# A change to a kernel

A Trainium2 kernel in raw Bass. Each change is traced through the code before it is run; then its result is given, and at the end why.

## The inputs

From the reference program:

~~~python
D_MODEL = 1024
BATCH = 1
SEQ = 256
DEPTH = 1
CHUNK = 64
Q_BLOCK = 2 * CHUNK
SB_HEADS = 8
SB_HEAD_DIM = 64
SB_WIDTH = SB_HEADS * SB_HEAD_DIM
SSM_GROUP = 16
SSM_WIDTH = 512
SSM_GROUPS = SSM_WIDTH // SSM_GROUP
SSM_STATE = 64
PLE_DIM = 256
N_EXPERTS = 32
TOP_K = 4
D_FF = D_MODEL
SWIGLU_LIMIT = 7.0
SWIGLU_ALPHA = 1.702
MOE_BLOCK = 256
EPS = 1e-6
IN_COLS = 3 * SB_WIDTH + SSM_WIDTH + 2 * D_MODEL
kernel_name = "hybrid_stickbreak_s5_moe_ple"
_drawn_inputs = setup_inputs
def setup_inputs(seed: int = 0) -> dict:
    key = jax.random.key(seed)
    ks = iter(jax.random.split(key, 40))
    f32 = jnp.float32
    L = DEPTH
    def nrm(shape, scale):
        return jax.random.normal(next(ks), shape, f32) * scale
    def gain(shape):
        return 1.0 + 0.05 * jax.random.normal(next(ks), shape, f32)
    n_idx = jnp.arange(SSM_STATE, dtype=f32)
    return {
        "x": nrm((BATCH, SEQ, D_MODEL), 1.0),
        "p": nrm((DEPTH, BATCH, SEQ, PLE_DIM), 1.0),
        "g_mix": gain((L, D_MODEL)),
        "w_in": nrm((L, D_MODEL, IN_COLS), D_MODEL ** -0.5),
        "g_q": gain((L, SB_HEAD_DIM)),
        "g_k": gain((L, SB_HEAD_DIM)),
        "w_attn_branch": nrm((L, SB_WIDTH, D_MODEL), SB_WIDTH ** -0.5),
        "a_re": -0.5 + nrm((L, SSM_GROUPS, SSM_STATE), 0.01),
        "a_im": math.pi * n_idx + nrm((L, SSM_GROUPS, SSM_STATE), 0.01),
        "log_dt": jax.random.uniform(next(ks), (L, SSM_GROUPS), f32,
                                     math.log(1e-3), math.log(1e-1)),
        "b_re": nrm((L, SSM_GROUPS, SSM_STATE, SSM_GROUP), (2 * SSM_GROUP) ** -0.5),
        "b_im": nrm((L, SSM_GROUPS, SSM_STATE, SSM_GROUP), (2 * SSM_GROUP) ** -0.5),
        "c_re": nrm((L, SSM_GROUPS, SSM_GROUP, SSM_STATE), (2 * SSM_STATE) ** -0.5),
        "c_im": nrm((L, SSM_GROUPS, SSM_GROUP, SSM_STATE), (2 * SSM_STATE) ** -0.5),
        "d_skip": gain((L, SSM_WIDTH)),
        "w_glu": nrm((L, SSM_WIDTH, 2 * D_MODEL), SSM_WIDTH ** -0.5),
        "b_glu": nrm((L, 2 * D_MODEL), 0.01),
        "w_out": nrm((L, D_MODEL, D_MODEL), D_MODEL ** -0.5),
        "g_ffn": gain((L, D_MODEL)),
        "w_router": nrm((L, D_MODEL, N_EXPERTS), D_MODEL ** -0.5),
        "b_router": nrm((L, N_EXPERTS), 0.01),
        "w_up": nrm((L, N_EXPERTS, D_MODEL, 2 * D_FF), D_MODEL ** -0.5),
        "b_up": nrm((L, N_EXPERTS, 2 * D_FF), 0.01),
        "w_down": nrm((L, N_EXPERTS, D_FF, D_MODEL), D_FF ** -0.5),
        "b_down": nrm((L, N_EXPERTS, D_MODEL), 0.01),
        "g_ple_gate": gain((L, D_MODEL)),
        "w_ple_gate": nrm((L, D_MODEL, D_MODEL), D_MODEL ** -0.5),
        "w_ple_proj": nrm((L, PLE_DIM, D_MODEL), PLE_DIM ** -0.5),
        "g_ple_post": gain((L, D_MODEL)),
    }
def setup_inputs(seed=0):
    import zlib
    import numpy as np
    out = dict(_drawn_inputs(seed))
    spreads = {}
    factors = {'g_q': 2.717,
     'g_k': 3.195,
     'a_re': 8.0,
     'b_re': 3.043,
     'b_im': 3.704,
     'b_glu': 5.382,
     'b_up': 8.0,
     'b_down': 8.0,
     'g_ple_gate': 6.874}
    for name, (base, spread) in spreads.items():
        noise = np.random.default_rng([zlib.crc32(name.encode()), seed]).standard_normal(out[name].shape)
        drawn = base * np.exp(spread * noise) if base else spread * noise
        out[name] = __import__('jax').numpy.asarray(drawn.astype(out[name].dtype))
    for name, factor in factors.items():
        out[name] = (out[name] * factor).astype(out[name].dtype)
    return out
~~~

## The kernel

This version passes the check below. Parts that the changes do not touch are left out, as marked.

~~~python
from contextlib import ExitStack
import concourse.bass as bass
from concourse import mybir
P = 128
HALF = P // 2
BANK = 512
NBANKS = 8
F32 = mybir.dt.float32
BF16 = mybir.dt.bfloat16
I32 = mybir.dt.int32
ALU = mybir.AluOpType
ACT = mybir.ActivationFunctionType
AX = mybir.AxisListType.X
EPS = 1e-6
# ... lines 15 to 26 left out
CAP = 64
EARLY_GATES = 1
# ... lines 29 to 40 left out
def order_of_banks():
    def x(blk):
        return [f"x{4 * blk + j}" for j in range(4)]
    jobs = ["ht0", "ht1", "gm", "rs0", "ht2", "ht3", "rs1", "par", "q0", "q1", "par2", "k0", "k1", "v0", "qt0", "qt1", "kt0", "kt1", "v1"]
    jobs += ["bt0", "bt1", "ct0", "ct1", "u0", "z0", "z1", "u1", "z2", "z3", "z4", "z5", "o0", "g0", "z6", "z7", "o1"]
# ... lines 46 to 52 stand in the diff
                 w_glu, b_glu, w_out, g_ffn, w_router, b_router, w_up, b_up, w_down, b_down,
                 g_ple_gate, w_ple_gate, w_ple_proj, g_ple_post, out):
    _, SEQ, D = x.shape
    PLE = p.shape[3]
# ... lines 57 to 59 left out
    E = w_router.shape[2]
    F = w_down.shape[2]
    DH = g_q.shape[1]
    H = w_attn.shape[1] // DH
    TB = SEQ // P
    DT = D // P
    WT = W // P
# ... lines 67 to 69 left out
    BANKS = order_of_banks()
    with ExitStack() as ctx:
        def sem(name):
            return ctx.enter_context(nc.semaphore(name))
        def sb(name, cols, dt=F32):
            return ctx.enter_context(nc.sbuf_tensor(name, [P, cols], dt))
        PLACES, PLACE = 9, 4096
        ring = sb("ring", PLACES * PLACE)
        arena = sb("arena", 14848)
        ident = sb("ident", P)
# ... lines 80 to 87 left out
        bank = [ctx.enter_context(nc.psum_tensor(f"bank{i}", [P, BANK], F32)) for i in range(NBANKS)]
        def area(at, *dims):
            n = 1
            for d in dims:
                n *= d
            ap = ring[:, at:at + n] if at < PLACES * PLACE else arena[:, at - PLACES * PLACE:at - PLACES * PLACE + n]
            if len(dims) == 2:
                return ap.rearrange("p (a b) -> p a b", a=dims[0])
            if len(dims) == 3:
                return ap.rearrange("p (a b c) -> p a b c", a=dims[0], b=dims[1])
            return ap
        def spread(ap, n):
            return ap.unsqueeze(2).broadcast_to([ap.shape[0], ap.shape[1], n])
        A_TC, A_Q, A_K, A_QT, A_KT, A_X, A_HT, A_V, A_UT, A_OT, A_GY, A_GATE, A_BT, A_CT = (
# ... lines 102 to 114 left out
        GATE = area(A_GATE, 2 * DT, SEQ)
# ... lines 116 to 118 left out
        SOFT = area(A_Q, 4, 384)
# ... lines 120 to 128 left out
        B_BAR = area(A_GATE + 1024, 2, TILES, 2 * GC)
        C_RAW = area(A_GATE + 2048, 2, WT, N)
        C_MASK = area(A_GATE + 2560, 2, WT, P)
        S5 = area(A_GATE + 3584, 32, TILES)
        PR = area(A_OT, P)
        LDT = area(A_OT + 128, 2)
        SZ = area(A_X, 4, SEQ)
# ... lines 136 to 142 stand in the diff
        ACTT = area(A_V + 3072, WT, P)
        Y = area(A_V + 2048, 512)
        WSEL = area(A_V + 3584, TB, P)
        WSELT = area(A_V + 3840, TB, P)
        BUP = area(A_V, 512)
        BUP_IN = area(A_V + 2048, 2 * 512)
        ACTS = area(A_V + 2048, 3, 512)
        SELF = area(A_BT + 2048, CAP)
        PLEV = area(A_X, TB, D)
        GPOST = area(A_BT, D)
        PIN = area(A_BT + 1024, TB, PLE)
        PT_IN = area(A_BT + 1024, PLE // P, SEQ)
        BDOWN = area(A_BT + 1536, 512)
# ... lines 156 to 164 left out
        WR = area(R0 + 612, DT, E)
# ... lines 166 to 173 left out
        P_DSKIP, P_BGLU, P_GQ, P_GK = 0, 4, 20, 21
# ... lines 175 to 178 left out
        SSQ = small[:, 112:120]
# ... lines 180 to 193 left out
        TABLE = small[:, 284:285]
# ... lines 195 to 198 left out
        ONES = small[:, 448:576]
        full = [sem(f"full{i}") for i in range(NBANKS)]
        free = [sem(f"free{i}") for i in range(NBANKS)]
        arrived = [sem(f"arrived{i}") for i in range(PLACES)]
# ... lines 203 to 209 stand in the diff
                 "pg_sig fin_set stored dve_step act_step pool_step").split()
        S = {n: sem(n) for n in names}
        moe_names = ("sel_set wsel_set pick_set wt_full wt_set gx_full xs_set up_g up_u g_set sig_set act_set at_full "
                     "at_set y_full y_set sc_full sc_add dve_step").split()
        M = {n: sem("e_" + n) for n in moe_names}
        W_ORDER = [("in", i) for i in range(8)] + [("attn", 0)] + [("glu", 0), ("glu", 1)] + [("out", 0), ("out", 1)]
        EARLY = (7, 2, 3, 4, 5, 6)
# ... lines 217 to 226 stand in the diff
            return ring[:, i * PLACE:(i + n) * PLACE]
# ... lines 228 to 235 stand in the diff
                for c in range(PER_EXPERT if n < E else 2):
                    if not (n < E and c % 2 and together(n, c - 1)):
                        count[spot(n, c)] += 1
                        last[n, c] = count[spot(n, c)]
            return last, count
        LOAD, LOADS = loads()
        PER_PERIOD = [sum(spot(n, c) == i for n, c in LOAD if FIRST <= n < FIRST + PERIOD) for i in range(PLACES)]
# ... lines 243 to 246 left out
        def weight(key, a):
            return place(TURN[key][0]).rearrange("p (a n) -> p a n", a=a)
        def expert_source(e, c, n=1):
            one = slice(e, e + 1) if isinstance(e, int) else bass.ds(e, 1)
            if c < 4:
                rows, k = w_up[0, one, 4 * P * (c // 2):4 * P * (c // 2 + 1), :], 2
            else:
                rows, k = w_down[0, one, :, :], 4
# ... lines 255 to 258 left out
        def wait_full(eng, job):
            eng.wait_ge(full[BANKS[job][0]], BANKS[job][1] + 1)
        def release(ins, job):
            return ins.then_inc(free[BANKS[job][0]], 1)
        def released(eng, job):
            eng.wait_ge(free[BANKS[job][0]], BANKS[job][1] + 1)
        def ps(job):
            return bank[BANKS[job][0]]
# ... lines 267 to 295 left out
        GX, UG, UU, WTB, ATB, YB = 0, 1, 2, 3, 4, 5
# ... lines 297 to 300 left out
        PARTS = [(0, slice(0, 512), GX), (0, slice(512, D), 6), (1, slice(0, 512), 7), (1, slice(512, 768), UG),
# ... lines 302 to 306 left out
        def later_rows():
            rows = [(PR2[P_DSKIP:P_DSKIP + WT, :], d_skip[0].rearrange("(k p) -> k p", p=P)),
# ... lines 309 to 313 left out
        def _(sp):
            for t in range(TB):
                sp.dma_start(X[:, t, :], x[0, t * P:(t + 1) * P, :]).then_inc(S[f"x_in_{t}"], 16)
# ... lines 317 to 325 left out
            def load(at, src):
                sp.dma_start(place(at).rearrange("p (a n) -> p a n", a=src.shape[1]), src).then_inc(arrived[at], 16)
            def load_rows(at, src, n=1):
                sp.dma_start(place(at, n), src).then_inc(arrived[at], 16)
            held = {}
            for key in W_ORDER:
                at = TURN[key][0]
                if at in held:
                    wait_full(sp, held[at])
                src = source(key)
                if key == ("in", 0):
                    half = place(at).rearrange("p (a n) -> p a n", a=DT)
                    sp.dma_start(half[:, 0:DT // 2, :], src[:, 0:DT // 2, :]).then_inc(S["half_in"], 16)
                    sp.dma_start(half[:, DT // 2:, :], src[:, DT // 2:, :]).then_inc(arrived[at], 16)
                    for to, row in later_rows():
                        sp.dma_start(to, row).then_inc(S["later_in"], 16)
# ... lines 342 to 344 left out
                if key == ("in", 1):
                    sp.wait_ge(S["b_zero"], 1)
                    for r, src in enumerate((b_re, b_im)):
                        for q in range(2):
                            sp.dma_start(B_RAW[q * N:(q + 1) * N, r, :, q * GC:(q + 1) * GC],
                                         src[0].rearrange("(t q) n c -> q n t c", q=2)[q]).then_inc(S["bc_in"], 16)
                    for r, src in enumerate((c_re, c_im)):
# ... lines 352 to 363 stand in the diff
                    sp.wait_ge(READ[c + 3], n - 1)
                else:
                    sp.wait_ge(READ[c - 3], n)
            def load_piece(n, like, c):
                left(n, c)
                if isinstance(n, int) and (n, c) in HALVES:
                    for h, sem in enumerate((S[HALVES[n, c]], arrived[spot(n, c)])):
                        cols = slice(h * PLACE // 2, (h + 1) * PLACE // 2)
                        sp.dma_start(place(spot(n, c))[:, cols], expert_source(n, c)[:, cols]).then_inc(sem, 16)
# ... lines 373 to 392 left out
            for c, at in enumerate(GATE_AT):
                left(E, c)
                sp.dma_start(place(at), w_ple_gate[0, 4 * P * c:4 * P * (c + 1), :].rearrange("(p k) n -> p (k n)", p=P)).then_inc(
                    arrived[at], 16)
            sp.wait_ge(S["flag_set"], 1)
            crowd = sp.value_load(flag[0:1, 0:1], min_val=0, max_val=SEQ)
            with sp.If(crowd > CAP):
                sp.wait_ge(M["y_full"], E)
                with sp.Fori(0, E) as e:
                    with sp.Fori(0, PASSES) as j:
                        n = E + e * PASSES + j
                        for c in range(PER_EXPERT):
                            sp.wait_ge(READ[c], n)
                            load_rows(OVER[c], expert_source(e, c))
            for i, (t, cols, _) in enumerate(PARTS):
                sp.wait_ge(S["fin_set"], i + 1)
                sp.dma_start(out[0, t * P:(t + 1) * P, cols], X2[:, t, cols]).then_inc(S["stored"], 16)
            sp.wait_ge(S["stored"], 16 * len(PARTS))
        @block.gpsimd
        def _(pool):
# ... lines 413 to 429 left out
            pool.memset(area(A_GATE, 2 * TILES * 2 * GC), 0.0).then_inc(S["b_zero"], 1)
# ... lines 431 to 434 left out
            for i in range(TILES):
# ... lines 436 to 439 left out
                for s, table in enumerate((COS, SIN)):
                    pool.tensor_tensor(pairs(BACK[:, j, s, :]), pairs(ROT[:, i % 3, :]),
                                       table[:, i:i + 1, :].broadcast_to([P, 2, SEQ]), ALU.mult).then_inc(S["back_set"], 1)
            wait_full(pool, "g7")
            for t in range(TB):
                pool.dma_start(X2[:, t, :], x[0, t * P:(t + 1) * P, :]).then_inc(S["x_again"], 16)
            released(pool, "y3")
# ... lines 447 to 460 stand in the diff
            act.dma_start(GM[0:DT, :], g_mix[0].rearrange("(k p) -> k p", p=P)).then_inc(S["gain_mix_in"], 16)
            act.dma_start(LDT[32:48, :], log_dt[0].rearrange("(t q) -> t q", q=2)).then_inc(S["dt_in"], 16)
            for at, src in poles():
                act.dma_start(at, src).then_inc(S["params_in"], 16)
            act.wait_ge(S["ident_set"], 1)
            act.activation(RSTD[:, 0:TB], ident[:, 0:TB], ACT.Sqrt)
            for t in range(TB):
                act.wait_ge(S[f"x_in_{t}"], 16)
                act.activation(X_SQ[:, t, :], X[:, t, :], ACT.Square, accum_out=SSQ[:, t:t + 1]).then_inc(S["x_sq"], 1)
            for t in range(TB):
                act.wait_ge(S["x_ms"], t + 1)
                act.activation(RSTD[:, t:t + 1], SSQ[:, t:t + 1], ACT.Sqrt).then_inc(S["x_root"], 1)
            for i, job in enumerate(("q0", "q1", "k0", "k1")):
                wait_full(act, job)
                act.activation(SQ[:, i, :], ps(job)[:, :], ACT.Square).then_inc(S["head_sq"], 1)
# ... lines 476 to 481 left out
            act.activation(HSQ, HSQ, ACT.Sqrt).then_inc(S["head_root"], 1)
# ... lines 483 to 528 left out
            early = GATE[:, 0:2 * EARLY_GATES, :]
            act.activation(early, early, ACT.Sigmoid).then_inc(S["early_gates_set"], 1)
# ... lines 531 to 535 left out
            for i in range(DT):
                wait_full(act, f"glu{i}")
                if i >= 4:
                    act.wait_ge(S["mixed_set"], i - 3)
                act.activation(SZ[:, i % 4, :], ps(f"glu{i}")[:, SEQ:2 * SEQ], ACT.Sigmoid,
                               bias=PAR2[:, P_BGLU + DT + i:P_BGLU + DT + i + 1]).then_inc(S["sz_set"], 1)
            act.wait_ge(S["mixed_set"], DT)
            act.dma_start(GFFN.rearrange("p (c k) -> p c k", k=4),
                          g_ffn[0].rearrange("(c p k) -> p c k", p=P, k=4)).then_inc(S["gain_in"], 16)
            act.dma_start(GROUT.rearrange("p (c k) -> p c k", k=2),
                          g_ffn[0].rearrange("(c p k) -> p c k", p=P, k=2)).then_inc(S["router_in"], 16)
            act.dma_start(WR.rearrange("p (c k) n -> p c k n", k=2),
                          w_router[0].rearrange("(c p k) n -> p c k n", p=P, k=2)).then_inc(S["router_in"], 16)
# ... lines 549 to 556 stand in the diff
                act.activation(BUP[rows, :].rearrange("p (m j) -> p m j", j=4),
# ... lines 558 to 565 stand in the diff
                act.wait_ge(S["x2_ms"], t + 1)
                act.activation(RSTD[:, 2 + t:3 + t], SSQ[:, 2 + t:3 + t], ACT.Sqrt).then_inc(S["x2_root"], 1)
                act.wait_ge(S["x2_normal"], t + 1)
                cs = slice(0, 2 - t)
                act.activation(XN[:, t, :].rearrange("p (c k m) -> p c k m", c=2, k=4)[:, cs],
                               X2[:, t, :].rearrange("p (c m k) -> p c k m", c=2, k=4)[:, cs],
                               ACT.Copy, scale=RSTD[:, 2 + t:3 + t]).then_inc(S["xn_set"], 1)
            def cast(t, i):
                if i:
                    act.wait_ge(S[f"rest_set_{t}"], i)
                else:
                    act.wait_ge(S["xn_set"], t + 1)
# ... lines 578 to 592 stand in the diff
            for t in range(TB):
                act.activation(GATES[:, t, :], LOGIT[:, t, 0:E], ACT.Exp, bias=NTOP[:, t:t + 1]).then_inc(S["exp_set"], 1)
            cast(1, 1)
            cast(1, 2)
# ... lines 597 to 622 left out
            act.activation(PRT, PSQ[:, 0:TB], ACT.Sqrt).then_inc(S["pp_root"], 1)
# ... lines 624 to 650 left out
        def _(dve):
            st = Steps(dve, S["dve_step"])
            T = lambda i: S5[:, i, :]
            def ts(*a):
                return st.link(dve.tensor_scalar(*a))
# ... lines 656 to 659 left out
            def mean_plus_eps(ap, n):
                return dve.tensor_scalar(ap, ap, 1.0 / n, EPS, ALU.mult, ALU.add)
# ... lines 662 to 820 left out
            for i in range(DT):
                job = f"glu{i}"
                z = SZ[:, i % 4, :]
                dve.wait_ge(S["sz_set"], i + 1)
                release(dve.scalar_tensor_tensor(z, ps(job)[:, 0:SEQ], PAR2[:, P_BGLU + i:P_BGLU + i + 1], z,
                                                 ALU.add, ALU.mult), job)
                released(dve, job)
# ... lines 828 to 833 stand in the diff
            tt(EYES[:, 0:E], EYES[:, 0:E], EYES2, ALU.add)
            dve.wait_ge(S["slots_set"], 1)
            st.did(dve.tensor_copy(SLOT, SLOT_I))
# ... lines 837 to 839 left out
            def rest(i):
                dve.wait_ge(M["gx_full"], 1)
                dve.wait_ge(S["cast_set"], i + 1)
                dve.tensor_tensor(XN[:, 1, :], XN[:, 1, :], XB[1][:, i, :], ALU.subtract).then_inc(S["rest_set_1"], 1)
# ... lines 844 to 854 left out
            def pick(m, e):
                dve.tensor_copy(PICK, EYES[:, at(e)].broadcast_to([P, CAP])).then_inc(m["pick_set"], 1)
            pick(M, 0)
            def add_output(job, t, cols):
                wait_full(dve, job)
                part = X2[:, t, cols]
                release(dve.tensor_tensor(part, part, ps(job)[:, 0:cols.stop - cols.start], ALU.add), job)
            def turned(job, t, k0, n):
                wait_full(dve, job)
                release(dve.tensor_copy(H2T[:, k0:k0 + n, t * P:(t + 1) * P], pairs(ps(job)[:, 0:n * P], n)), job)
            def choose(t):
                wait_full(dve, f"lg{t}")
# ... lines 867 to 872 left out
                dve.tensor_tensor(CHOSEN[:, t, :], LEFT[:, t, 0:E], LOGIT[:, t, 0:E],
                                  ALU.not_equal).then_inc(S["chosen_set"], 1)
            def ranked(t):
                wait_full(dve, f"rk{t}")
                dve.wait_ge(S["chosen_set"], t + 1)
                release(dve.scalar_tensor_tensor(RANK[:, t, 0:E], ps(f"rk{t}")[:, 0:E], 1.0, CHOSEN[:, t, :],
                                                 ALU.add, ALU.mult), f"rk{t}")
# ... lines 880 to 907 stand in the diff
            dve.wait_ge(S["x2_normal"], 2)
            dve.tensor_scalar(XN[:, 1, 512:].rearrange("p (k m) -> p k m", k=4),
                              X2[:, 1, 512:].rearrange("p (m k) -> p k m", k=4),
                              RSTD[:, 3:4], None, ALU.mult).then_inc(S["xn_half"], 1)
# ... lines 912 to 922 left out
            last.then_inc(S["top_set"], 1)
# ... lines 924 to 950 left out
            def add_up(m, n, last=False):
                for q in range(4):
                    t, c = divmod(q, 2)
                    dve.wait_ge(m["sc_full"], n * 4 + q + 1)
                    part = X2[:, t, 512 * c:512 * (c + 1)]
# ... lines 956 to 1031 left out
        def _(pe):
            I = ident[:, :]
            def take(job):
                at, use = BANKS[job]
                if use:
                    pe.wait_ge(free[at], use)
                return bank[at]
            def done(ins, job):
                return ins.then_inc(full[BANKS[job][0]], 1)
            def arrive(key):
                at, use = TURN[key]
                pe.wait_ge(arrived[at], 16 * (use + 1))
# ... lines 1044 to 1121 left out
            def s5_in(blk):
                bs = [take(f"x{4 * blk + j}") for j in range(4)]
                for r in range(2):
                    for j in range(4):
                        rows = slice(32 * j, 32 * j + 32)
# ... lines 1127 to 1140 left out
            for s in range(PAIRS + 2):
                if s < PAIRS:
                    zs = [take(f"z{2 * s + q}") for q in range(2)]
                    for k, (lo, n) in enumerate(((0, SEQ), (P, P))):
                        for q in range(2):
                            rows = slice(DH * q, DH * (q + 1))
# ... lines 1147 to 1153 left out
                if 1 <= s <= PAIRS:
                    for h in (2 * s - 2, 2 * s - 1):
                        b, sp = ps(f"z{h}"), SOFT[:, h % 4, :]
# ... lines 1157 to 1159 left out
                        pe.matmul(b[:, SEQ:SEQ + P], neg_tri[:, :], sp[:, SEQ:], start=False, stop=True,
                                  skip_group_check=True).then_inc(S["cum_full"], 1)
# ... lines 1162 to 1207 left out
            for i in range(DT):
                b = take(f"glu{i}")
                for h in range(2):
                    m = i + DT * h
                    for k in range(WT):
                        if i == 0 and h == 0:
                            pe.wait_ge(S["gelu_set"], k + 1)
# ... lines 1215 to 1239 stand in the diff
                for k in range(n):
# ... lines 1241 to 1251 stand in the diff
                for w in range(2):
                    for h in range(2):
                        rows = slice(E * (2 * w + h), E * (2 * w + h + 1))
                        pe.matmul(bank[UG + w][HALF * h:HALF * (h + 1), :], PICK[rows, :], BUP[rows, :], start=True, stop=False)
            def gather_first(t, ds):
                for d in ds:
                    to = bank[GX if d < 4 else YB][:, CAP * (d % 4):CAP * (d % 4 + 1)]
                    if t == 0:
                        for part in range(3):
                            pe.matmul(to, XB[0][:, part, P * d:P * (d + 1)], SELB[:, 0, :],
                                      start=(d % 4 == 0 and part == 0), stop=False, skip_group_check=True)
                    else:
                        last = pe.matmul(to, XN[:, 1, P * d:P * (d + 1)], SELF, start=False, stop=True, skip_group_check=True)
                return last if t else None
# ... lines 1266 to 1306 stand in the diff
            pe.wait_ge(S["chosen_set"], 2)
            done(pe.matmul(b_rk[:, 0:E], tri_b[:, :], CHOSEN[:, 1, :], start=False, stop=True), "rk1")
            vacant(YB)
            gather_first(0, range(4, DT))
            pe.wait_ge(M["sel_set"], 1)
            pe.wait_ge(S["xn_set"], 2)
            gather_first(1, range(4)).then_inc(S["gx_half"], 1)
            pe.wait_ge(S["xn_half"], 1)
# ... lines 1315 to 1320 left out
            def gather(m, n):
                pe.wait_ge(m["sel_set"], n + 1)
                for d in range(DT):
                    for i in range(3 * TB):
                        part, t = divmod(i, TB)
                        last = pe.matmul(bank[GX][:, CAP * d:CAP * (d + 1)], XB[t][:, part, P * d:P * (d + 1)], SELB[:, t, :],
                                         start=(i == 0), stop=(i == 3 * TB - 1))
                last.then_inc(m["gx_full"], 1)
            def chunk(at, c):
                return place(at).rearrange("p (a n) -> p a n", a=2 if c < 4 else 4)
            def up(m, n, piece_in, beside=None, first=False):
                if first:
                    pe.wait_ge(S["xs_half"], 1)
                else:
                    pe.wait_ge(m["xs_set"], n + 1)
                for c in range(4):
                    if first and c == 2:
                        pe.wait_ge(m["xs_set"], n + 1)
                    halves = isinstance(n, int) and (n, c) in HALVES
                    if halves:
                        pe.wait_ge(S[HALVES[n, c]], 16)
                    piece = chunk(spot(n, c) if halves else piece_in(c), c)
                    for k in (2 * c, 2 * c + 1):
                        if halves and k == 2 * c + 1:
                            piece_in(c)
                        for w in range(2):
                            for h in range(2):
                                columns = piece[:, k % 2, F * w:F * (w + 1)].rearrange("p (m h j) -> p h m j", h=2, j=4)
                                last = pe.matmul(bank[UG + w][HALF * h:HALF * (h + 1), :].rearrange("p (m j) -> p m j", j=4),
                                                 XS[:, k, :], columns[:, h, :, :], start=False, stop=(k == DT - 1))
                            if k == DT - 1:
                                last.then_inc(m[("up_g", "up_u")[w]], 1)
                    if c < 3:
                        last.then_inc(READ[c], 1)
                    if beside is not None:
                        beside(c)
            def turn_ahead(i, alone=False):
                for k in (2 * i, 2 * i + 1):
                    rows = X2[:, :, 512 * (k // 4):512 * (k // 4 + 1)].rearrange("p t (m k) -> p t k m", k=4)
# ... lines 1360 to 1364 left out
            def scatter_turned():
                for i in range(4):
                    for k in (2 * i, 2 * i + 1):
                        rows = slice(HALF * (k // 4), HALF * (k // 4 + 1))
                        last = pe.matmul(bank[XT3B[i]][:, SEQ * (k % 2):SEQ * (k % 2 + 1)],
                                         Y[rows, :].rearrange("p (m k) -> p k m", k=4)[:, k % 4, :],
                                         WSELT[rows, :, :].rearrange("p t n -> p (t n)"), start=False, stop=True,
                                         skip_group_check=True)
                    last.then_inc(S["xt3_full"], 1)
            def down(m, n, piece_in, bias_of_next=True, bias_too=False):
                if bias_too:
                    pe.wait_ge(S["pp_set"], 2 * TB)
                    pe.wait_ge(S["gt_set"], 1)
                pe.wait_ge(m["act_set"], n + 1)
                rows = ACTS[:, 1, :].rearrange("p (m j) -> p j m", j=4)
                for j in range(4):
                    last = pe.transpose(bank[ATB][:, P * j:P * (j + 1)], rows[:, j, :], I)
                last.then_inc(m["at_full"], 1)
                pe.wait_ge(m["wsel_set"], n + 1)
                for t in range(TB):
                    last = pe.transpose(bank[WTB][:, P * t:P * (t + 1)], WSEL[:, t, :], I)
                last.then_inc(m["wt_full"], 1)
                if isinstance(n, int) and n == E - 1:
                    turn_ahead(3)
                pe.wait_ge(m["at_set"], n + 1)
                for h in range(2):
                    halves = isinstance(n, int) and (n, 4 + h) in HALVES
                    if halves:
                        pe.wait_ge(S[HALVES[n, 4 + h]], 16)
                    piece = chunk(spot(n, 4 + h) if halves else piece_in(4 + h), 4 + h)
                    for j in range(4):
                        if halves and j == 2:
                            piece_in(4 + h)
                        for c in range(2):
                            last = pe.matmul(bank[YB][HALF * c:HALF * (c + 1), :], ACTT[:, j, HALF * h:HALF * (h + 1)],
                                             piece[:, j, 512 * c:512 * (c + 1)],
                                             start=(h == 0 and j == 0), stop=(h == 1 and j == 3))
                    last.then_inc(READ[4 + h], 1)
                if bias_of_next:
                    up_bias(m, n + 1)
                pe.wait_ge(m["wt_set"], n + 1)
                pe.wait_ge(m["y_set"], n + 1)
                if isinstance(n, int) and n == E - 1:
                    scatter_turned()
                for q in range(4):
                    t, c = divmod(q, 2)
                    rows = slice(HALF * c, HALF * (c + 1))
                    if bias_too:
                        own = slice(E * q, E * (q + 1))
                        pe.matmul(bank[SCATTER[q]][:, :], GT[own, t, :], BDOWN[own, :], start=True, stop=False)
                    at = (SCATTER_LAST if isinstance(n, int) and n == E - 1 else SCATTER)[q]
                    pe.matmul(bank[at][:, :], WSELT[rows, t, :], Y[rows, :], start=not bias_too,
                              stop=True).then_inc(m["sc_full"], 1)
            def ring_piece(like, g=0):
                def arrive_at(c):
                    at = spot(like, c)
                    if (like, c) in LOAD:
                        pe.wait_ge(arrived[at], g * (16 * PER_PERIOD[at]) + 16 * LOAD[like, c])
                    return at
                return arrive_at
            def over_piece(passed):
                def arrive_at(c):
                    at = OVER[c]
                    pe.wait_ge(arrived[at], passed * 16 + 16 * (LOADS[at] + 1))
                    return at
                return arrive_at
            def embeddings(c):
                if c == 0:
                    pe.wait_ge(M["sc_add"], 4 * ASIDE)
                    pe.wait_ge(S["ple_in"], 32)
# ... lines 1435 to 1449 left out
                else:
                    pe.wait_ge(S["down_bias_in"], 16 * 4)
# ... lines 1452 to 1461 left out
            def period(g, aside=False):
                for j in range(FIRST, FIRST + PERIOD):
                    n = g * PERIOD + j
                    here = ring_piece(j, g)
                    now = aside and j == FIRST
                    up(M, n, here, beside=embeddings if now else None)
                    gather(M, n + 1)
                    down(M, n, here, bias_too=now)
            with pe.Fori(0, (ASIDE - FIRST) // PERIOD) as g:
                period(g)
# ... lines 1472 to 1480 stand in the diff
            for i in range(3):
                turn_ahead(i)
            down(M, E - 1, ring_piece(E - 1), bias_of_next=False)
# ... lines 1484 to 1499 left out
            def gate(part, ks):
                t, cols, at = PARTS[part]
                if part == 4:
                    pe.wait_ge(M["sc_add"], 4 * (E - 1) + 1)
                for k in ks:
                    if part == 0 and k % 4 == 0:
                        pe.wait_ge(S["xt3_set"], 1 + k // 4)
                        pe.wait_ge(arrived[GATE_AT[k // (DT // 2)]], 16 * LOAD[E, k // (DT // 2)])
# ... lines 1508 to 1541 left out
~~~

## The check

Each version is built for the chip and then run in the instruction-level simulator with its race detector on. The run must end, and the outputs must be finite and agree with the reference within bounds. A version can fail by a data race, a semaphore race, a deadlock, NaN or inf, wrong values, a read of memory that it has not written, or a refusal by the build. The simulator fills memory that was never written with NaN and refuses most reads of bytes that still belong to an earlier tile.

## Change 1, to the kernel above

~~~diff
--- before.py
+++ after.py
@@ -46,7 +46,7 @@
     jobs += ["o2", "g1", "o3", *x(0), "g2", *x(1), "g3", "y0", "g4", *x(2), "g5", "y1", "g6", *x(3), "g7", "y2"]
     jobs += ["a0", "a1", "a2", "y3", "a3"]
     jobs += [f"glu{i}" for i in range(8)]
-    jobs += ["out0", "out1", "out2", "xt0", "xt1", "out3", "xt2", "lg0", "rk0", "out4", "xt3", "xt4", "lg1", "rk1"]
+    jobs += ["outa", "outb", "outc", "xt0", "xt1", "out3", "xt2", "lg0", "rk0", "out4", "xt3", "xt4", "lg1", "rk1"]
     lead = -len(jobs) % NBANKS
     return {name: ((i + lead) % NBANKS, i // NBANKS) for i, name in enumerate(jobs)}
 def hybrid_layer(nc, x, p, g_mix, w_in, g_q, g_k, w_attn, a_re, a_im, log_dt, b_re, b_im, c_re, c_im, d_skip,
@@ -136,7 +136,11 @@
         X2 = area(A_HT, TB, D)
         XN = area(A_V + 2048, TB, D)
         JUNK = area(A_V + 3072, D)
-        H2T = area(A_QT, DT, SEQ)
+        H2T = area(A_X, DT, SEQ)
+        OUT_W = [[ring[:, PLACE * at:PLACE * (at + 1)].rearrange("p (j a n) -> p j a n", j=2, a=4)[:, j] for j in range(2)]
+                 for at in (6, 7)]
+        W_SUM = [area(A_Q, 4, 512), area(A_Q + 2048, 4, 512), OUT_W[1][0], area(A_BT, 4, 512)]
+        M_SUM = [area(A_GATE + 2048 + at, 4, P) for at in (0, 512, 1536, 1024)]
         XB = [area(at, 1536).bitcast(BF16).rearrange("p (s d) -> p s d", s=3) for at in (A_GATE + 2048, A_GATE)]
         WPP = area(A_X, PLE // P, D)
         XS = area(A_V + 512, DT, CAP)
@@ -203,7 +207,7 @@
         names = ("x_in_0 x_in_1 half_in gain_mix_in params_in later_in dt_in bc_in ident_set odd_set b_zero x_sq x_ms x_root x_normal dt_rows angle_set "
                  "sine_set turn_set bbar_set pool_tables_set head_sq head_ms head_ms_all head_root heads_set "
                  "abs_set soft_set sp_set cum_full early_gates_set back_set gelu_set sz_set mixed_set x_again "
-                 "x2_sq x2_ms x2_root x2_normal xn_set xn_half router_in router_set slots_set top_set exp_set chosen_set sel_first_set "
+                 "x2_sq x2_ms x2_root x2_normal xn_set xn_half w_sum m_sum prod_full prod_read router_in router_set slots_set top_set exp_set chosen_set sel_first_set "
                  "gx_half xs_half cnt_full flag_set gates_ready "
                  "down_bias_in gain_in gate_gain_in cast_set cast_first_set rest_set_0 rest_set_1 up_bias_in up_bias_set post_in ple_in pp_ms pp_root "
                  "pt_full pt_set pp_full pp_set gt_full gt_set over_done late_0 late_1 late_2 xt3_late xt3_again xt3_read xt3_again_set x3_set x3_sq x3_ms x3_root xt3_full xt3_set pg_full "
@@ -217,10 +221,10 @@
         TURN = {k: (EARLY[i % 6], i // 6) for i, k in enumerate(W_ORDER)}
         PER_EXPERT = 6
         FIRST, PERIOD = 3, 3
-        LAST = FIRST + (E - 1 - FIRST) // PERIOD * PERIOD
+        LAST = FIRST + 8 * PERIOD
         ASIDE = FIRST + 3 * PERIOD
         LAST_READ = {("in", 3): "u1", ("in", 0): "q1", ("in", 1): "k1", ("in", 2): "v1", ("attn", 0): "a3",
-                     ("glu", 0): "glu7", ("glu", 1): "glu7", ("out", 0): "out2", ("out", 1): "out4"}
+                     ("glu", 0): "glu7", ("glu", 1): "glu7", ("out", 0): "out4", ("out", 1): "out4"}
         LAST_READ.update({("in", 4 + i): f"g{2 * i + 1}" for i in range(4)})
         READ = {c: sem(f"read{c}") for c in (0, 1, 2, 4)} | {3: M["up_u"], 5: M["y_full"]}
         def place(i, n=1):
@@ -228,8 +232,8 @@
         def spot(n, c):
             return (PER_EXPERT * n + c) % PLACES
         def together(n, c):
-            return FIRST <= n < LAST and spot(n, c) < PLACES - 1
-        HALVES = {(LAST, 3): "late_0", (E - 1, 3): "late_1", (E - 1, 5): "late_2"}
+            return FIRST <= n <= LAST and spot(n, c) < PLACES - 1
+        HALVES = {(E - 2, 3): "late_0", (E - 1, 3): "late_1", (E - 1, 5): "late_2"}
         def loads():
             last, count = {}, [sum(at == i for at, _ in TURN.values()) for i in range(PLACES)]
             for n in range(E + 1):
@@ -352,12 +356,18 @@
                         sp.dma_start(C_RAW[:, r, :, :],
                                      src[0].rearrange("(b g) c n -> (g c) b n", b=WT)).then_inc(S["bc_in"], 16)
             released(sp, "y3")
-            for i in range(PLACES):
+            for i in (0, 1, 2, 3, 4, 5, 6, 8, 7):
                 at = spot(0, i)
-                if at in held:
+                if at == TURN["out", 0][0]:
+                    sp.wait_ge(S["prod_full"], 2)
+                    sp.wait_ge(S["w_sum"], 4)
+                elif at == TURN["out", 1][0]:
+                    sp.wait_ge(S["prod_full"], 6)
+                elif at in held:
                     wait_full(sp, held[at])
                 elif at == PLACES - 1:
-                    wait_full(sp, "lg1")
+                    sp.wait_ge(S["prod_full"], 4)
+                    sp.wait_ge(S["w_sum"], 4)
                 load_rows(at, expert_source(i // PER_EXPERT, i % PER_EXPERT))
             def left(n, c):
                 if c < 3:
@@ -447,14 +457,28 @@
             wait_full(pool, "a3")
             for g in range(4):
                 rows = slice(E * g, E * (g + 1))
-                pool.dma_start(BDOWN[rows, :], b_down[0, :, 512 * (g % 2):512 * (g % 2 + 1)]).then_inc(S["down_bias_in"], 16)
                 pool.dma_start(BUP_IN[rows, :], b_up[0, :, F * (g // 2):F * (g // 2 + 1)]).then_inc(S["up_bias_in"], 16)
-            pool.dma_start(GPOST, g_ple_post[0:1, :].broadcast_to([P, D])).then_inc(S["post_in"], 16)
-            pool.wait_ge(S["mixed_set"], DT)
             pool.iota(SLOT_I, [[1, SEQ]], base=1, channel_multiplier=0).then_inc(S["slots_set"], 1)
+            for c in range(2):
+                at, use = TURN["out", c]
+                pool.wait_ge(arrived[at], 16 * (use + 1))
+            pool.tensor_tensor(W_SUM[0], OUT_W[1][0], OUT_W[0][0], ALU.subtract).then_inc(S["w_sum"], 1)
+            pool.wait_ge(S["w_sum"], 1)
+            pool.tensor_tensor(W_SUM[1], OUT_W[1][1], W_SUM[0], ALU.subtract).then_inc(S["w_sum"], 1)
+            pool.tensor_tensor(W_SUM[2], OUT_W[1][1], OUT_W[1][0], ALU.subtract).then_inc(S["w_sum"], 1)
+            pool.wait_ge(S["w_sum"], 3)
+            pool.tensor_tensor(W_SUM[3], OUT_W[0][1], W_SUM[1], ALU.subtract).then_inc(S["w_sum"], 1)
             for i in range(2):
                 pool.wait_ge(S["cast_first_set"], i + 1)
                 pool.tensor_tensor(XN[:, 0, :], XN[:, 0, :], XB[0][:, i, :], ALU.subtract).then_inc(S["rest_set_0"], 1)
+            wait_full(pool, "lg1")
+            pool.dma_start(WPP, w_ple_proj[0].rearrange("(k p) n -> p k n", p=P)).then_inc(S["ple_in"], 16)
+            wait_full(pool, "out4")
+            pool.dma_start(PIN, p[0, 0].rearrange("(t p) n -> p t n", p=P)).then_inc(S["ple_in"], 16)
+            for g in range(4):
+                rows = slice(E * g, E * (g + 1))
+                pool.dma_start(BDOWN[rows, :], b_down[0, :, 512 * (g % 2):512 * (g % 2 + 1)]).then_inc(S["down_bias_in"], 16)
+            pool.dma_start(GPOST, g_ple_post[0:1, :].broadcast_to([P, D])).then_inc(S["post_in"], 16)
         @block.scalar
         def _(act):
             st = Steps(act, S["act_step"])
@@ -549,8 +573,6 @@
             act.dma_start(BROUT, b_router[0:1, :].broadcast_to([P, E])).then_inc(S["router_in"], 16)
             act.dma_start(GPLE.rearrange("p (c k) -> p c k", k=4),
                           g_ple_gate[0].rearrange("(c p k) -> p c k", p=P, k=4)).then_inc(S["gate_gain_in"], 16)
-            act.dma_start(WPP, w_ple_proj[0].rearrange("(k p) n -> p k n", p=P)).then_inc(S["ple_in"], 16)
-            act.dma_start(PIN, p[0, 0].rearrange("(t p) n -> p t n", p=P)).then_inc(S["ple_in"], 16)
             act.wait_ge(S["up_bias_in"], 16 * 4)
             for g in range(4):
                 rows = slice(E * g, E * (g + 1))
@@ -558,8 +580,8 @@
                                BUP_IN[rows, :].rearrange("p (m h j) -> p h m j", h=2, j=4)[:, g % 2, :, :],
                                ACT.Copy).then_inc(S["up_bias_set"], 1)
             act.wait_ge(S["up_bias_set"], 4)
-            def squared(t, job, cols, to):
-                released(act, job)
+            act.activation(TABLE, ident[:, 0:1], ACT.Sqrt)
+            def squared(t, cols, to):
                 act.activation(JUNK[:, cols], X2[:, t, cols], ACT.Square,
                                accum_out=SSQ[:, to:to + 1]).then_inc(S["x2_sq"], 1)
             def normal(t):
@@ -578,15 +600,21 @@
                     if t:
                         act.wait_ge(S["xn_half"], 1)
                 act.activation(XB[t][:, i, :], XN[:, t, :], ACT.Copy).then_inc(S[("cast_first_set", "cast_set")[t]], 1)
-            released(act, "out0")
-            squared(0, "out1", slice(0, D), 2)
+            act.wait_ge(S["prod_read"], 2)
+            squared(0, slice(0, 512), 4)
+            act.wait_ge(S["prod_read"], 5)
+            squared(0, slice(512, D), 2)
             normal(0)
+            act.wait_ge(S["prod_full"], 5)
             cast(0, 0)
-            squared(1, "out2", slice(0, 512), 3)
+            act.wait_ge(S["prod_read"], 6)
+            squared(1, slice(512, D), 3)
+            released(act, "out3")
+            squared(1, slice(0, 256), 6)
             cast(0, 1)
-            squared(1, "out3", slice(512, 768), 6)
             cast(0, 2)
-            squared(1, "out4", slice(768, D), 7)
+            released(act, "out4")
+            squared(1, slice(256, 512), 7)
             normal(1)
             cast(1, 0)
             act.wait_ge(S["top_set"], 1)
@@ -828,6 +856,14 @@
                 tt(z, z, GATE[:, DT + i, :], ALU.mult)
                 dve.tensor_tensor(GATE[:, i, :], GATE[:, i, :], z, ALU.add).then_inc(S["mixed_set"], 1)
             dve.wait_ge(S["mixed_set"], DT)
+            early = [GATE[:, 0:4, P * t:P * (t + 1)] for t in range(TB)]
+            late = [GATE[:, 4:DT, P * t:P * (t + 1)] for t in range(TB)]
+            dve.tensor_tensor(M_SUM[0], early[1], late[1], ALU.add).then_inc(S["m_sum"], 1)
+            dve.wait_ge(S["m_sum"], 1)
+            dve.tensor_tensor(M_SUM[1], M_SUM[0], early[0], ALU.subtract).then_inc(S["m_sum"], 1)
+            dve.tensor_tensor(M_SUM[2], early[0], early[1], ALU.subtract).then_inc(S["m_sum"], 1)
+            dve.wait_ge(S["m_sum"], 2)
+            dve.tensor_tensor(M_SUM[3], late[0], M_SUM[1], ALU.subtract).then_inc(S["m_sum"], 1)
             st.did(dve.memset(EYES[:, E:], 0.0))
             st.did(dve.tensor_tensor(EYES[:, 0:E], ident[:, 0:E], ident[:, E:2 * E], ALU.add))
             tt(EYES2, ident[:, 2 * E:3 * E], ident[:, 3 * E:], ALU.add)
@@ -880,28 +916,44 @@
                 released(dve, f"rk{t}")
                 return dve.tensor_scalar(SELF if t else SELB[:, 0, :], SLOT[:, 0:CAP], RANK[:, t, 0:1], None, ALU.is_equal)
             dve.wait_ge(S["x_again"], 16 * TB)
-            add_output("out0", 0, slice(0, 512))
-            add_output("out1", 0, slice(512, D))
+            added = 0
+            def add_product(t, c, at, full_by, after=0):
+                nonlocal added
+                dve.wait_ge(S["prod_full"], full_by)
+                if after:
+                    dve.wait_ge(S["prod_read"], after)
+                part = X2[:, t, 512 * c:512 * (c + 1)]
+                added += 1
+                return dve.tensor_tensor(part, part, ps(at)[:, :], ALU.add).then_inc(S["prod_read"], 1)
+            add_product(0, 0, "outa", 1)
+            release(add_product(0, 0, "outb", 2, 1), "outb")
+            add_product(1, 1, "outc", 3)
+            add_product(0, 1, "outa", 4)
+            release(add_product(0, 1, "outc", 5, 4), "outc")
             dve.wait_ge(S["router_in"], 16 * 3)
             dve.tensor_tensor(WR, WR, spread(GROUT, E), ALU.mult).then_inc(S["router_set"], 1)
             dve.wait_ge(S["x2_sq"], 1)
-            mean_plus_eps(SSQ[:, 2:3], D).then_inc(S["x2_ms"], 1)
+            ts(SSQ[:, 4:5], SSQ[:, 4:5], D * EPS, None, ALU.add)
+            dve.wait_ge(S["x2_sq"], 2)
+            dve.tensor_scalar(SSQ[:, 2:3], SSQ[:, 2:3], SSQ[:, 4:5], 1.0 / D, ALU.add, ALU.mult).then_inc(S["x2_ms"], 1)
             dve.wait_ge(S["x2_root"], 1)
             dve.reciprocal(RSTD[:, 2:3], RSTD[:, 2:3]).then_inc(S["x2_normal"], 1)
-            add_output("out2", 1, slice(0, 512))
+            add_product(1, 1, "outa", 6, 3)
+            release(add_product(1, 0, "outa", 6), "outa")
             turned("xt0", 0, 0, 4)
             turned("xt1", 0, 4, 4)
-            add_output("out3", 1, slice(512, 768))
-            dve.wait_ge(S["x2_sq"], 3)
+            dve.wait_ge(S["prod_read"], 7)
+            add_output("out3", 1, slice(0, 256))
+            dve.wait_ge(S["x2_sq"], 4)
             ts(SSQ[:, 6:7], SSQ[:, 6:7], SSQ[:, 3:4], D * EPS, ALU.add, ALU.add)
             dve.wait_ge(S["x2_normal"], 1)
             choose(0)
-            turned("xt2", 1, 0, 4)
-            turned("xt3", 1, 4, 2)
+            turned("xt2", 1, 4, 4)
+            turned("xt3", 1, 0, 2)
             ranked(0).then_inc(S["sel_first_set"], 1)
-            add_output("out4", 1, slice(768, D))
-            turned("xt4", 1, 6, 2)
-            dve.wait_ge(S["x2_sq"], 4)
+            add_output("out4", 1, slice(256, 512))
+            turned("xt4", 1, 2, 2)
+            dve.wait_ge(S["x2_sq"], 5)
             dve.tensor_scalar(SSQ[:, 3:4], SSQ[:, 7:8], SSQ[:, 6:7], 1.0 / D, ALU.add, ALU.mult).then_inc(S["x2_ms"], 1)
             dve.wait_ge(S["x2_root"], 2)
             dve.reciprocal(RSTD[:, 3:4], RSTD[:, 3:4]).then_inc(S["x2_normal"], 1)
@@ -1215,25 +1267,14 @@
                         last = pe.matmul(b[:, SEQ * h:SEQ * (h + 1)], weight(("glu", k // 2), 2)[:, k % 2, P * m:P * (m + 1)],
                                          GY[:, k, :], start=(k == 0), stop=(k == WT - 1))
                 done(last, f"glu{i}")
-            def output(i):
-                t, c = divmod(i, 2)
-                b = take(f"out{i}")
-                arrive(("out", c))
-                for k in range(DT):
-                    if i == 0:
-                        pe.wait_ge(S["mixed_set"], k + 1)
-                    last = pe.matmul(b[:, :], GATE[:, k, t * P:(t + 1) * P], weight(("out", c), DT)[:, k, :],
-                                     start=(k == 0), stop=(k == DT - 1))
-                done(last, f"out{i}")
-            def output_half(h, ks):
-                job = f"out{3 + h}"
-                b = take(job) if ks[0] == 0 else ps(job)
-                cols = slice(SEQ * h, SEQ * (h + 1))
+            def product(job, of, w, ks=range(4), start=False, stop=True, cols=slice(0, 512)):
+                b = ps(job)[:, 0:cols.stop - cols.start]
                 for k in ks:
-                    last = pe.matmul(b[:, 0:SEQ], GATE[:, k, P:2 * P], weight(("out", 1), DT)[:, k, cols],
-                                     start=(k == 0), stop=(k == DT - 1))
-                if ks[-1] == DT - 1:
-                    done(last, job)
+                    last = pe.matmul(b, of[:, k, :], w[:, k, cols], start=start and k == 0, stop=stop and k == 3,
+                                     skip_group_check=True)
+                return last
+            def quarter(j, t):
+                return GATE[:, 4 * j:4 * (j + 1), P * t:P * (t + 1)]
             def turn(job, t, k0, n):
                 b = take(job)
                 rows = X2[:, t, :].rearrange("p (c m k) -> p c k m", c=DT // 2, k=2)
@@ -1241,11 +1282,12 @@
                     c, j = divmod(k0 + k, 2)
                     last = pe.transpose(b[:, P * k:P * (k + 1)], rows[:, c, j, :], I)
                 done(last, job)
-            def logits(t, ks):
-                b = take(f"lg{t}") if ks[0] == 0 else ps(f"lg{t}")
+            def logits(t, ks, first=False, stop=False):
+                b = take(f"lg{t}") if first else ps(f"lg{t}")
                 for k in ks:
-                    last = pe.matmul(b[:, 0:E], H2T[:, k, t * P:(t + 1) * P], WR[:, k, :], start=(k == 0), stop=(k == DT - 1))
-                if ks[-1] == DT - 1:
+                    last = pe.matmul(b[:, 0:E], H2T[:, k, t * P:(t + 1) * P], WR[:, k, :], start=(first and k == ks[0]),
+                                     stop=(stop and k == ks[-1]))
+                if stop:
                     done(last, f"lg{t}")
             def up_bias(m, n):
                 pe.wait_ge(m["pick_set"], n + 1)
@@ -1266,41 +1308,59 @@
             def vacant(*banks):
                 for i in banks:
                     pe.wait_ge(free[i], sum(1 for at, _ in BANKS.values() if at == i))
-            output(0)
-            output(1)
-            output(2)
-            released(pe, "out0")
-            released(pe, "out1")
+            take("outa")
+            arrive(("out", 0))
+            pe.wait_ge(S["mixed_set"], 4)
+            product("outa", quarter(0, 0), OUT_W[0][0], start=True).then_inc(S["prod_full"], 1)
+            take("outb")
+            pe.wait_ge(S["mixed_set"], DT)
+            product("outb", quarter(1, 0), OUT_W[0][1], start=True).then_inc(S["prod_full"], 1)
+            take("outc")
+            pe.wait_ge(S["w_sum"], 2)
+            pe.wait_ge(S["m_sum"], 2)
+            product("outc", M_SUM[0], W_SUM[0], start=True).then_inc(S["prod_full"], 1)
+            pe.wait_ge(S["prod_read"], 1)
+            product("outa", M_SUM[1], W_SUM[1]).then_inc(S["prod_full"], 1)
+            pe.wait_ge(S["prod_read"], 3)
+            pe.wait_ge(S["m_sum"], 4)
+            arrive(("out", 1))
+            product("outc", M_SUM[3], OUT_W[1][1]).then_inc(S["prod_full"], 1)
+            pe.wait_ge(S["prod_read"], 4)
+            pe.wait_ge(S["w_sum"], 4)
+            product("outa", M_SUM[2], W_SUM[2]).then_inc(S["prod_full"], 1)
+            pe.wait_ge(S["prod_read"], 5)
             turn("xt0", 0, 0, 4)
             turn("xt1", 0, 4, 4)
-            output_half(0, range(DT))
+            take("out3")
+            done(product("out3", quarter(1, 1), W_SUM[3], start=True, cols=slice(0, 256)), "out3")
             pe.wait_ge(S["router_set"], 1)
             released(pe, "xt0")
             released(pe, "xt1")
-            logits(0, range(DT))
-            released(pe, "out2")
-            turn("xt2", 1, 0, 4)
-            output_half(1, range(4))
+            logits(0, range(DT), first=True, stop=True)
+            pe.wait_ge(S["prod_read"], 6)
+            turn("xt2", 1, 4, 4)
+            take("out4")
+            product("out4", quarter(1, 1), W_SUM[3], ks=(0, 1), start=True, cols=slice(256, 512))
             released(pe, "out3")
-            turn("xt3", 1, 4, 2)
-            output_half(1, (4, 5))
+            turn("xt3", 1, 0, 2)
+            product("out4", quarter(1, 1), W_SUM[3], ks=(2,), cols=slice(256, 512))
             pe.wait_ge(S["chosen_set"], 1)
             done(pe.matmul(take("rk0")[:, 0:E], tri_b[:, :], CHOSEN[:, 0, :], start=True, stop=True), "rk0")
             released(pe, "xt2")
-            logits(1, range(4))
-            output_half(1, (6, 7))
+            logits(1, range(4, DT), first=True)
+            done(product("out4", quarter(1, 1), W_SUM[3], ks=(3,), cols=slice(256, 512)), "out4")
             released(pe, "xt3")
-            logits(1, (4, 5))
+            logits(1, (0, 1))
             b_rk = take("rk1")
             pe.matmul(b_rk[:, 0:E], ones_b[:, :], CHOSEN[:, 0, :], start=True, stop=False)
             released(pe, "out4")
-            turn("xt4", 1, 6, 2)
+            turn("xt4", 1, 2, 2)
             vacant(GX)
             pe.wait_ge(S["sel_first_set"], 1)
             pe.wait_ge(S["cast_first_set"], 3)
             gather_first(0, range(4))
             released(pe, "xt4")
-            logits(1, (6, 7))
+            logits(1, (2, 3), stop=True)
             vacant(UG, UU)
             pe.wait_ge(S["up_bias_set"], 4)
             up_bias(M, 0)
@@ -1472,9 +1532,10 @@
             period((ASIDE - FIRST) // PERIOD, True)
             with pe.Fori((ASIDE - FIRST) // PERIOD + 1, (LAST - FIRST) // PERIOD) as g:
                 period(g)
-            up(M, LAST, ring_piece(LAST))
-            gather(M, LAST + 1)
-            down(M, LAST, ring_piece(LAST))
+            for n in range(LAST, E - 1):
+                up(M, n, ring_piece(n))
+                gather(M, n + 1)
+                down(M, n, ring_piece(n))
             crowd = pe.value_load(flag[0:1, 0:1], min_val=0, max_val=SEQ)
             up(M, E - 1, ring_piece(E - 1))
             pe.wait_ge(M["sc_add"], 4 * (E - 1))
~~~

### Trace

1. Inventory, in diff order.
- Job list: `out0..out2` become `outa`, `outb`, `outc`; the length stays the same.
- Areas: `H2T` moves to `A_X`. `OUT_W` views places 6 and 7. `W_SUM` uses `A_Q`, `A_Q + 2048`, place 7 and `A_BT`. `M_SUM` uses the second half of `GATE`.
- Semaphores `w_sum`, `m_sum`, `prod_full`, `prod_read` are added.
- `LAST`, `LAST_READ`, `together` and `HALVES` change.
- SP: the expert loads into places 6, 7 and 8 are reordered and gated by the new counts.
- Pool: four weight sums are added; the `BDOWN`, `GPOST`, `WPP` and `PIN` loads move later.
- ACT: a Sqrt table touch, and square sums over new slices into `SSQ` 4, 2, 3, 6, 7.
- DVE: four `M_SUM` ops, `add_product`, new column order for `out3`, `out4` and `xt2..xt4`.
- PE: `output` and `output_half` are replaced by `product`; `logits` takes `first`/`stop`.
- PE tail: iterations from `LAST` to `E - 2` are unrolled.

2. Is the algebra right? Write A[t][j] for the row/contraction blocks and B[j][c] for `OUT_W[c][j]`. `M_SUM` is S1 = A10+A11, S2 = S1-A00, S3 = A00-A10, S4 = A01-S2. `W_SUM` is T1 = B01-B00, T2 = B11-T1, T3 = B11-B01, and B10-T2. The bank `outa` holds A00·B00, then +S2·T2, then +S3·T3. `outc` holds S1·T1, then +S4·B11. Block (0,0) takes `outa` at 1 and `outb`. Block (0,1) takes `outa` at 4 and `outc` at 5. Block (1,1) takes `outc` at 3 and `outa` at 6. Block (1,0) takes `outa` at 6 and A11·(B10-T2). These are Winograd's formulas with the last sign folded in, so the values agree.

3. Can a partial sum be read while PE adds to it? The second product into `outa` waits `prod_read` 1, which is the read of `outa` at 1. The second into `outc` waits 3, the read of `outc`. The third into `outa` waits 4, again after its reader. Each bank's first product has `start=True`, later ones have `start=False`, and no other group uses the bank meanwhile. The Trainium skill's PSUM page allows a synchronised read in mid-accumulation. These three banks are ordered.

4. Do the sums overwrite live bytes? `W_SUM[2]` lands on `OUT_W[1][0]`, whose other reader is `W_SUM[0]`, and `pool.wait_ge(S["w_sum"], 1)` precedes it. `W_SUM[1]` and `W_SUM[2]` come before the wait for 3, and `W_SUM[3]` reads `W_SUM[1]` after it. `M_SUM` offsets are 0, 512, 1536, 1024 within the half; the three 512-word parts of `XB[0]` sit at 0, 512, 1024. `act.wait_ge(S["prod_full"], 5)` comes before `cast(0, 0)`, and S1, S2 and S4 have been read by product 5. S3 lies beyond `XB[0]`. The pool ops are SBUF only, so they are legal there.

5. Are SP's reloads gated? Places 6 and 7 are those of `("out", 0)` and `("out", 1)`: index 11 gives `EARLY[5]` = 6, index 12 gives `EARLY[0]` = 7. Place 6 waits `prod_full` 2 and `w_sum` 4. Place 7 waits `prod_full` 6, which follows the last reads of B11 and T3. Place 8 waits `prod_full` 4 after T1 and T2 are used. The definition of `A_Q` is left out; the waits fit its lying in place 8.

6. Which bank and use number does each new job have? The job counts are 19 + 17 = 36, then 12 singles and 16 `x` jobs give 64, then 5 give 69, 8 `glu` give 77, and 14 more give 91. `lead` = -91 mod 8 = 5. Then:
- `outa`: i = 77, bank 2, use 9
- `outb`: 78, bank 3, use 9
- `outc`: 79, bank 4, use 9
- `xt0`: 80, bank 5, use 10; `xt1`: 81, bank 6, use 10
- `out3`: 82, bank 7, use 10
- `xt2`: 83, bank 0, use 10; `lg0`: 84, bank 1, use 10
- `rk0`: 85, bank 2, use 10
- `out4`: 86, bank 3, use 10
- `xt3`: 87, bank 4, use 10.

7. Who increments `full` for the three new jobs? The consumer wait is `eng.wait_ge(full[BANKS[job][0]], BANKS[job][1] + 1)`, and `done` is the printed increment: `ins.then_inc(full[BANKS[job][0]], 1)`. The removed `output(i)` ended with `done(last, f"out{i}")`. The replacements are `product("outa", ...).then_inc(S["prod_full"], 1)` and the same for `outb` and `outc`; `product` returns `last` without `done`. So banks 2, 3 and 4 receive nothing in `full` for use 9, while their index in `BANKS` still counts that use.

8. What do the next jobs on those banks see? Bank 4: uses 0 to 8 give `full[4]` = 9. `outc` adds 0. `turn("xt3", 1, 0, 2)` calls `done` and makes it 10. `turned("xt3", 1, 0, 2)` on DVE waits `full[4] >= 10 + 1 = 11`. Could an earlier job in the omitted code have signalled twice? The passing code's `add_output("out2", ...)` waited for `full[4] >= 10` as the sign that its matmuls were finished; a surplus increment would have let it read early, so the count was exact. It is one short now.

9. Is PE able to reach `xt3`, and what follows? `take` uses `free`, and `release(..., "outc")`, `"outb"` and `"outa"` keep `free` correct: `take("xt3")` waits `free[4] >= 10` and gets it. DVE passes `xt0`, `xt1`, `out3`, `choose(0)` and `xt2`, whose banks 5, 6, 7, 1 and 0 had a `done` each time. DVE then stops at `xt3`. PE issues `xt3`, the k = 2 part of `out4`, `rk0`, `logits(1, range(4, DT), first=True)` and `done` of `out4`, then stops at `released(pe, "xt3")`, since that release belongs to the stopped DVE op. ACT stops at `released(act, "out4")`; Pool waits for `lg1`; SP is held later through `READ`. No printed instruction can supply the missing increment. Bank 2 for `ranked(0)` and bank 3 for `add_output("out4", ...)` would be short in the same way.

10. The remaining places. The ACT square counts are 1 to 5, and the DVE waits 1, 2, 4, 5 match. `SSQ[:, 4:5]` has `D * EPS` added before use in the mean. `logits(1, ...)` starts at k = 4 and stops at k = 3, with each `H2T` quarter released beforehand. `WPP` over `H2T` waits for `lg1`; `PIN` and `GPOST` over `W_SUM[3]` wait for `out4`. `LAST` = 27 unrolls 27 to 30, with halves at 30 and 31. None fails before step 9.

11. Weighing. The arithmetic and the new hand-overs by `prod_full` and `prod_read` hold. The per-bank `full` counts do not: `outa`, `outb` and `outc` keep a use number but never signal it. The stop at `turned("xt3", ...)` is certain on every schedule, and no race, unwritten read or refusal was found ahead of it. The forecast is a hang, with DVE waiting on `full[4]` for 11 and PE waiting on DVE.

Verdict before the run: it deadlocks (chance of passing: 4 in 100).

### Result

The version was refused by the build.

~~~text
AssertionError: I-1469: 2 semaphore updates (prod_read, free3) on one instruction; bass accepts 1. The compiler would reject free3. Put free3 on a later instruction.
  line 1599, in kernel: hybrid_layer(nc, *args)
  line 678, in hybrid_layer: @block.vector
  line 929, in _: release(add_product(0, 0, "outb", 2, 1), "outb")
  line 266, in release: return ins.then_inc(free[BANKS[job][0]], 1)
~~~

## Trying a fix

The message names `prod_read` and `free3` on one instruction: `add_product` already ends in `.then_inc(S["prod_read"], 1)`, and `release` adds `free[3]`, as `outb` is job 77 + 1 in bank 3. The same slip stands at `outc` (bank 4) and `outa` (bank 2). Behind it lies the fault of steps 7 to 9: these jobs never increment `full`. A repair can leave neither count expecting them. Putting `done` beside `prod_full` would double an update on PE. So the three jobs, whose hand-overs are `prod_full` and `prod_read`, stay outside both bank counts: the later jobs `rk0`, `out4`, `xt3` get use 9. `out4` and `xt3` follow PE's wait for `prod_read` 6; `rk0` follows `chosen_set`, behind DVE's wait for 7.

~~~diff
--- before.py
+++ after.py
@@ -49,5 +49,7 @@
     jobs += ["outa", "outb", "outc", "xt0", "xt1", "out3", "xt2", "lg0", "rk0", "out4", "xt3", "xt4", "lg1", "rk1"]
     lead = -len(jobs) % NBANKS
-    return {name: ((i + lead) % NBANKS, i // NBANKS) for i, name in enumerate(jobs)}
+    order = {name: ((i + lead) % NBANKS, i // NBANKS) for i, name in enumerate(jobs)}
+    apart = dict(order[name] for name in ("outa", "outb", "outc"))
+    return {name: (at, use - int(use > apart.get(at, use))) for name, (at, use) in order.items()}
 def hybrid_layer(nc, x, p, g_mix, w_in, g_q, g_k, w_attn, a_re, a_im, log_dt, b_re, b_im, c_re, c_im, d_skip,
                  w_glu, b_glu, w_out, g_ffn, w_router, b_router, w_up, b_up, w_down, b_down,
@@ -927,8 +929,8 @@
                 return dve.tensor_tensor(part, part, ps(at)[:, :], ALU.add).then_inc(S["prod_read"], 1)
             add_product(0, 0, "outa", 1)
-            release(add_product(0, 0, "outb", 2, 1), "outb")
+            add_product(0, 0, "outb", 2, 1)
             add_product(1, 1, "outc", 3)
             add_product(0, 1, "outa", 4)
-            release(add_product(0, 1, "outc", 5, 4), "outc")
+            add_product(0, 1, "outc", 5, 4)
             dve.wait_ge(S["router_in"], 16 * 3)
             dve.tensor_tensor(WR, WR, spread(GROUT, E), ALU.mult).then_inc(S["router_set"], 1)
@@ -940,5 +942,5 @@
             dve.reciprocal(RSTD[:, 2:3], RSTD[:, 2:3]).then_inc(S["x2_normal"], 1)
             add_product(1, 1, "outa", 6, 3)
-            release(add_product(1, 0, "outa", 6), "outa")
+            add_product(1, 0, "outa", 6)
             turned("xt0", 0, 0, 4)
             turned("xt1", 0, 4, 4)
@@ -1308,5 +1310,5 @@
             def vacant(*banks):
                 for i in banks:
-                    pe.wait_ge(free[i], sum(1 for at, _ in BANKS.values() if at == i))
+                    pe.wait_ge(free[i], 1 + max(use for at, use in BANKS.values() if at == i))
             take("outa")
             arrive(("out", 0))
~~~

Each product read now carries only `prod_read`, and banks 2, 3 and 4 expect 9 earlier signals plus one from `rk0`, `out4` or `xt3`, which both `full` and `free` receive. `vacant` asks for 10 there, matching the releases. The risks are left-out code that counts bank uses by itself, and the unrolled tail from `LAST` = 27, whose counterparts on other engines are not printed. The printed hand-overs hold, so passing is more likely than not. Chance of passing: 72 in 100.

The patched version passed the check.

The run confirms that the kernel with both mends builds and passes; it was not run on a chip. It does not test either mend alone, so the hang without the count mend stays unproven. The patch cures the fault and keeps the new products. It gives up the bank hand-over for `outa`, `outb` and `outc`: `take` for `rk0`, `out4` and `xt3` no longer waits for their reads, which rests on earlier waits, and `wait_full` or `released` on those three would mislead.

## Why change 1 failed

The builder accepts one semaphore update on a `tensor_tensor` like this one, a rule that comes from its own message. Before the change `add_output` put only `release` on its `tensor_tensor`, and `output` put only `done` on its last matmul, so each had one update.

The second rule is about counts: where later waits on a bank's `full` or `free` count a job's use number, that job must raise that semaphore once, or the later waits must not count it. `done` and `release` kept this for `out0` to `out2`. In the patched version the three product jobs take no number that later jobs count.

On a chip. The build refuses this version, so no program exists and nothing reaches a chip.

The trace in hindsight. Step 9 went wrong. It says that "`release(..., "outc")`, `"outb"` and `"outa"` keep `free` correct" and never expands the call, although step 3 had already treated other reads by the same helper, `add_product`, as increments of `prod_read`. Step 11 then says that no refusal was found, though no step had counted updates per instruction. Its stop that is "certain on every schedule" and the verdict of a deadlock are wrong for the same reason: the build refuses the version before any schedule exists.

The missing `full` increments of steps 7 and 8 do stand in the printed code: the bank, use and value counts recount correctly, with 11 awaited on `full[4]` and 10 reached. No run shows that hang, since the build stops first. The patched version does not have it: `xt3` now has use 9, so its reader waits for 10.

To carry over. When a helper that already ends in `then_inc` is wrapped by another helper that also calls `then_inc`, expand both and count the semaphore updates on the single instruction; here the builder accepts one.
